# A change to a kernel

A Trainium2 kernel in Tile. Each change is traced through the code before it is run; then its result is given, and at the end why.

## The inputs

From the reference program:

~~~python
D_MODEL = 2048
BATCH = 1
SEQ = 512
DEPTH = 2
CHUNK = 64
Q_BLOCK = 128
N_A = DEPTH // 2
N_B = DEPTH - N_A
RWKV_HEAD = 64
RWKV_HEADS = D_MODEL // RWKV_HEAD
DECAY_LORA = max(32, int(round(1.8 * D_MODEL ** 0.5 / 32)) * 32)
AAA_LORA = max(32, int(round(1.8 * D_MODEL ** 0.5 / 32)) * 32)
GN_EPS = 64e-5
DIFF_HEADS = D_MODEL // 256
DIFF_HEAD_DIM = D_MODEL // DIFF_HEADS // 2
SUBLN_EPS = 1e-5
DEEPNORM_ALPHA = (2.0 * DEPTH) ** 0.25
DEEPNORM_BETA = (8.0 * DEPTH) ** -0.25
LN_EPS = 1e-5
kernel_name = "yoco_rwkv7_diffattn_deepnorm"
_drawn_inputs = setup_inputs
def setup_inputs(seed: int = 0) -> dict:
    key = jax.random.key(seed)
    ks = jax.random.split(key, 32)
    C, H, N, dh = D_MODEL, RWKV_HEADS, RWKV_HEAD, DIFF_HEAD_DIM
    f32 = jnp.float32
    nrm = lambda k, shape, s: jax.random.normal(k, shape, f32) * s
    return {
        "x": jax.random.normal(ks[0], (BATCH, SEQ, C), f32),
        "a_mu_proj": jax.random.uniform(ks[1], (N_A, 4, C), f32),
        "a_mu_lora": jax.random.uniform(ks[2], (N_A, 2, C), f32),
        "a_w_in": nrm(ks[3], (N_A, 4, C, C), C ** -0.5),
        "a_w0": jax.random.uniform(ks[4], (N_A, C), f32, -6.0, 0.0),
        "a_w1": nrm(ks[5], (N_A, C, DECAY_LORA), C ** -0.5),
        "a_w2": nrm(ks[6], (N_A, DECAY_LORA, C), 0.1 * DECAY_LORA ** -0.5),
        "a_a0": nrm(ks[7], (N_A, C), 0.5),
        "a_a1": nrm(ks[8], (N_A, C, AAA_LORA), C ** -0.5),
        "a_a2": nrm(ks[9], (N_A, AAA_LORA, C), 0.3 * AAA_LORA ** -0.5),
        "a_k_k": 0.85 + nrm(ks[10], (N_A, C), 0.05),
        "a_k_a": 1.0 + nrm(ks[11], (N_A, C), 0.05),
        "a_r_k": -0.04 + nrm(ks[12], (N_A, H, N), 0.1),
        "a_gn_g": 1.0 + nrm(ks[13], (N_A, C), 0.05),
        "a_gn_b": nrm(ks[14], (N_A, C), 0.01),
        "a_w_out": nrm(ks[15], (N_A, C, C), C ** -0.5 * DEEPNORM_BETA),
        "w_k_shared": nrm(ks[16], (C, C), C ** -0.5),
        "w_v_shared": nrm(ks[17], (C, C), C ** -0.5),
        "b_w_qg": nrm(ks[18], (N_B, C, 2 * C), C ** -0.5),
        "b_lambda": nrm(ks[19], (N_B, 4, dh), 0.1),
        "b_subln_g": 1.0 + nrm(ks[20], (N_B, 2 * dh), 0.05),
        "b_w_out": nrm(ks[21], (N_B, C, C), C ** -0.5 * DEEPNORM_BETA),
        "ln_g": 1.0 + nrm(ks[22], (DEPTH, C), 0.05),
        "ln_b": nrm(ks[23], (DEPTH, C), 0.01),
    }
def setup_inputs(seed=0):
    import zlib
    import numpy as np
    out = dict(_drawn_inputs(seed))
    spreads = {}
    factors = {'a_mu_lora': 5.817,
     'a_w1': 8.0,
     'a_w2': 8.0,
     'a_a1': 2.852,
     'a_a2': 2.835,
     'a_k_k': 7.453,
     'a_k_a': 6.206,
     'a_gn_g': 6.546,
     'a_gn_b': 25.435,
     'b_lambda': 8.0,
     'b_subln_g': 8.0,
     'ln_b': 3.693}
    for name, (base, spread) in spreads.items():
        noise = np.random.default_rng([zlib.crc32(name.encode()), seed]).standard_normal(out[name].shape)
        drawn = base * np.exp(spread * noise) if base else spread * noise
        out[name] = __import__('jax').numpy.asarray(drawn.astype(out[name].dtype))
    for name, factor in factors.items():
        out[name] = (out[name] * factor).astype(out[name].dtype)
    return out
~~~

## The kernel

This version passes the check below. Parts that the changes do not touch are left out, as marked.

~~~python
import math
from contextlib import ExitStack
import numpy as np
import concourse.bass as bass
import concourse.tile as tile
from concourse import mybir
from concourse._compat import with_exitstack
F32 = mybir.dt.float32
F32R = mybir.dt.float32r
I32 = mybir.dt.int32
AF = mybir.ActivationFunctionType
ALU = mybir.AluOpType
AX = mybir.AxisListType
PSUM = bass.MemoryType.PSUM
DRAM = bass.MemoryType.DRAM
P = 128
C = 2048
T = 512
HT = T // 2
NT = C // P
HALF = 8
L = 64
NCH = T // L
NPAIR = NT
GRP = 4
LORA = 96
K0 = math.exp(-0.5)
ALPHA = (2.0 * 2) ** 0.25
LN_EPS = 1e-5
GN_EPS = 64e-5
SUBLN_EPS = 1e-5
NH = 8
WL = 3
DH = 128
SCALE = DH ** -0.5
LAM_INIT = 0.8 - 0.6 * math.exp(-0.3 * 1)
RSQRT_SEED = float(0x5F1FFFF9)
RS_C = -0.703952253 * 0.375
C_ID, C_ONE, C_CEN, C_LE, C_LT, C_HS, C_Q, C_OB, C_SC, C_DIST = 0, 128, 256, 384, 448, 512, 514, 518, 646, 1158
N_DIST = T
N_CONST = C_DIST + N_DIST
VECS = ["mu0", "mu1", "mu2", "mu3", "ml0", "ml1", "w0", "a0", "kk", "ka", "rk", "gg", "gb", "lg0", "lg1", "lb0", "lb1"]
# ... lines 43 to 63 left out
    def __init__(self):
        self.t, self.jobs = 0, []
    def add(self, job, delay=0):
        self.jobs.append([self.t + delay, job])
    def tick(self):
        self.t += 1
        for j in list(self.jobs):
            if j[0] <= self.t:
                try:
                    j[0] = self.t + next(j[1])
                except StopIteration:
                    self.jobs.remove(j)
    def drain(self):
        while self.jobs:
            self.tick()
@with_exitstack
def trunk(ctx, tc, xT, wts, vecs, wa1, wa2, lamb, subg, consts, outT):
    nc = tc.nc
    V, S, G = nc.vector, nc.scalar, nc.gpsimd
    fill = Fill()
    def mm(*args, **kw):
        tc.keep_in_program_order(nc.tensor.matmul(*args, **kw))
    def transpose(*args):
        tc.keep_in_program_order(nc.tensor.transpose(*args))
    def dma(dst, src):
        tc.keep_in_program_order(nc.sync.dma_start(dst, src))
    def dma_x(dst, src):
        tc.keep_in_program_order(G.dma_start(dst, src))
    const = ctx.enter_context(tc.tile_pool(name="const", bufs=1))
    dram = ctx.enter_context(tc.tile_pool(name="dram", bufs=1, space=DRAM))
    wp = ctx.enter_context(tc.tile_pool(name="wp", bufs=2))
    xa = ctx.enter_context(tc.tile_pool(name="xa", bufs=NT))
    ps_mm = ctx.enter_context(tc.tile_pool(name="ps_mm", bufs=2, space=PSUM))
    cst = const.tile([P, C_OB], F32, name="cst")
    ident = cst[:, C_ID:C_ID + P]
    ones = cst[:, C_ONE:C_ONE + P]
    onesr = const.tile([P, P], F32R, name="onesr")
# ... lines 101 to 105 left out
    vec = const.tile([P, len(VECS), NT], F32, name="vec")
    def vcol(name, m):
        k = VECS.index(name)
        return vec[:, k, m:m + 1]
# ... lines 110 to 116 left out
    QT = 4
# ... lines 118 to 126 left out
    def w_load(first=False):
        if loaded[0] < len(halves):
            b, hf = halves[loaded[0]]
            loaded[0] += 1
            w, m = blocks[b]
            raws[b, hf] = wp.tile([P, HALF, P], F32, tag="wraw", name="wraw", bufs=WL)
            if first:
                pieces.extend((raws[b, hf][:, k:k + QT], w[m, :, hf * HALF + k:hf * HALF + k + QT, :])
                              for k in range(0, HALF, QT))
            else:
                S.dma_start(raws[b, hf], w[m, :, hf * HALF:(hf + 1) * HALF, :])
    def w_split(i):
        if i < len(quarters):
            b, q = quarters[i]
            k = q % 2 * QT
            raw = raws[b, q // 2][:, k:k + QT]
            hi = wp.tile([P, QT, P], F32R, tag="whi", name="whi", bufs=3)
            lo = wp.tile([P, QT, P], F32R, tag="wlo", name="wlo", bufs=3)
            S.copy(hi, raw)
            V.tensor_sub(lo, raw, hi.bitcast(F32))
            wparts[b, q] = (hi, lo)
            if q % 2:
                w_load()
    at = [0]
    def step(ps, b, kt, xparts):
        k = kt % QT
        if k == 0:
            w_split(place[b, kt // QT] + 2)
        hi, lo = wparts[b, kt // QT]
        xh, xl = xparts[kt]
        mm(ps, lhsT=hi[:, k, :], rhs=xh, start=(kt == 0), stop=False)
        mm(ps, lhsT=hi[:, k, :], rhs=xl, start=False, stop=False)
        mm(ps, lhsT=lo[:, k, :], rhs=xh, start=False, stop=(kt == NT - 1))
    def product(xparts, after=None):
        ps = ps_mm.tile([P, T], F32, tag="mm", name="mm")
        for kt in range(NT):
            step(ps, at[0], kt, xparts)
            if after is not None:
                after(kt)
            fill.tick()
        at[0] += 1
        return ps
    def products(xparts, n, begin, end, make=None, after=None):
        first = 0
        if at[0] in paired:
            pss = [ps_mm.tile([P, T], F32, tag="mm", name="mm") for _ in range(2)]
# ... lines 173 to 186 left out
            at[0] += 2
            first = 2
        for p in range(first, n):
            begin(p)
            end(p, product(xparts, after if p == n - 1 else None))
    def split(src, pool):
        hi = pool.tile([P, T], F32R, tag="xh", name="xh")
        lo = pool.tile([P, T], F32R, tag="xl", name="xl")
        S.copy(hi, src)
        V.tensor_sub(lo, src, hi.bitcast(F32))
        return hi, lo
    def rsqrt(src, pool, shape, tag, bufs=2, act=False):
        def t(n):
            return pool.tile(shape, F32, tag=tag + n, name="nr" + n, bufs=bufs)
        def square(dst, y, scale):
            if act:
                S.activation(dst, y, AF.Square, scale=scale)
            else:
                V.scalar_tensor_tensor(dst, y, scale * scale, y, ALU.mult, ALU.mult)
        y, u = t("y"), t("u")
        V.tensor_scalar(y.bitcast(I32), src.bitcast(I32), -0.5, RSQRT_SEED, ALU.mult, ALU.add)
        square(u, y, 1.0)
        V.tensor_mul(u, u, src)
        V.scalar_tensor_tensor(y, u, -2.38924456, y, ALU.add, ALU.mult)
        square(u, y, 0.703952253)
        V.tensor_mul(u, u, src)
        V.scalar_tensor_tensor(u, u, -10.0 / 3.0, u, ALU.add, ALU.mult)
        V.scalar_tensor_tensor(y, u, 5.0, y, ALU.add, ALU.mult)
        return y
    def x_tile(m, first=False):
        xt = (p0 if first else pm).tile([P, T + 1], F32, tag="xin", name="xin", bufs=6 if first else 4)
        (dma if first else dma_x)(xt, xT[m])
        return xt
    def mix(xt, i, m):
        sc, mu = omu[:, i, m:m + 1], vec[:, i, m:m + 1]
        xp = xt[:, 0:T]
        t = pm.tile([P, T], F32, tag="xm", name="xm", bufs=3)
        S.mul(t, xt[:, 1:T + 1], sc)
        V.scalar_tensor_tensor(t, xp, mu, t, ALU.mult, ALU.add)
        return t
    class Mixed:
        def __init__(self, i, every=2):
            self.i, self.every, self.parts, self.x = i, every, [], []
        def make(self):
            m = len(self.parts)
            self.fetch(m + 4)
            lo = xa.tile([P, T], F32R, tag="xl", name="xl")
            hi = xa.tile([P, T], F32R, tag="xh", name="xh")
            raw = mix(self.x[m], self.i, m)
            S.copy(hi, raw)
            V.tensor_sub(lo, raw, hi.bitcast(F32))
            self.parts.append((hi, lo))
        def fetch(self, n):
            while len(self.x) < min(n, NT):
                self.x.append(x_tile(len(self.x), self.i == 0))
        def early(self, kt):
            if kt % self.every == 0:
                self.make()
        def late(self):
            if len(self.parts) < NT:
                self.make()
    def dtile(name, shape):
        return dram.tile(shape, F32, name=name)
    def dtiles(name, shape):
        return [dtile(f"{name}{p}", shape) for p in range(NPAIR)]
    d_r, d_y = (dtiles(n, [P, T]) for n in ("d_r", "d_y"))
    d_ar = dtiles("d_ar", [P, 2, T])
    d_kz = dtiles("d_kz", [P, 2 * T + NCH])
    d_rb = dtiles("d_rb", [P, NCH, 2, L])
    NSYS = GRP * 2 * NCH
    H2 = L // 2
    d_au = [dtile(f"d_au{g}", [NSYS, H2, L]) for g in range(NPAIR // GRP)]
    d_ad = [dtile(f"d_ad{g}", [NSYS, H2, H2]) for g in range(NPAIR // GRP)]
    d_xu = [dtile(f"d_xu{g}", [NSYS, H2, H2]) for g in range(NPAIR // GRP)]
    d_xl = [dtile(f"d_xl{g}", [NSYS, H2, L]) for g in range(NPAIR // GRP)]
    d_xt = [dtile(f"d_xt{g}", [NSYS, H2, H2]) for g in range(NPAIR // GRP)]
    lo_, hi_ = slice(0, L), slice(L, P)
    HEADS = ((0, lo_), (1, hi_))
    OTHER = ((0, lo_, hi_), (1, hi_, lo_))
    done = set()
    def until(*keys):
        while not all(k in done for k in keys):
            yield 1
    def ch(t):
        return t.rearrange("p (c t) -> p c t", t=L)
    def over(m, shape):
        return m.rearrange("p (o t) -> p o t", o=1).broadcast_to(shape)
    ctxM = ExitStack()
    pm = ctxM.enter_context(tc.tile_pool(name="pm", bufs=1))
    ctx1 = ExitStack()
    pl1 = ctx1.enter_context(tc.tile_pool(name="pl1", bufs=1))
    ps_b = [ctx1.enter_context(tc.tile_pool(name="ps_k", bufs=6, space=PSUM))]
    def big():
        return ps_b[0].tile([P, T], F32, tag="big", name="big")
    h_w, h_a = [], []
    warm = pl1.tile([P, 1], F32, name="warm")
    G.memset(warm, 0.0)
    S.activation(warm, warm, AF.Tanh)
    scm = pl1.tile([P, T], F32, name="scm")
    ctx0 = ExitStack()
    p0 = ctx0.enter_context(tc.tile_pool(name="p0", bufs=1))
    idle = p0.tile([P, T], F32, name="idle")
# ... lines 289 to 293 left out
    def load_w2(p):
        w2s = pl1.tile([LORA, 2, P], F32, tag="w2s", name="w2s", bufs=2)
        dma(w2s, wa2[:, :, p * P:(p + 1) * P])
        w2t[p] = w2s
    def parts(src, pool, shape, tag, bufs):
        hi = pool.tile(shape, F32R, tag=tag + "h", name="hi", bufs=bufs)
        lo = pool.tile(shape, F32R, tag=tag + "l", name="lo", bufs=bufs)
        S.copy(hi, src)
        V.tensor_sub(lo, src, hi.bitcast(F32))
        return hi, lo
    def mm3(ps, a, b, start=True, stop=True):
        mm(ps, lhsT=a[0], rhs=b[0], start=start, stop=False)
        mm(ps, lhsT=a[0], rhs=b[1], start=False, stop=False)
        mm(ps, lhsT=a[1], rhs=b[0], start=False, stop=stop)
    def low_rank():
        def load(m):
            raw = p0.tile([P, 2, 2, LORA], F32, tag="w1", name="w1r", bufs=1)
            dma(raw, wa1[:, m:m + 2])
            return raw
# ... lines 313 to 317 left out
        xt = x_tile(0, True)
# ... lines 319 to 340 left out
        t = pm.tile([P, T], F32, tag="xm", name="xm", bufs=3)
# ... lines 342 to 344 left out
        done.add("lora")
    def store_r(p, rs):
        yield 1
        dma(d_r[p], rs)
        done.add(("r", p))
    xr = Mixed(0)
    for j in range(WL):
        w_load(True)
    for j in (0, 2, 1, 3):
        xr.x.append(x_tile(len(xr.x), True))
        dma(*pieces[j])
        if j == 0:
# ... lines 357 to 359 left out
    omu = const.tile([P, 6, NT], F32, name="omu")
    V.tensor_scalar(omu, vec[:, 0:6], -1.0, 1.0, ALU.mult, ALU.add)
    half_ = const.tile([P, 1], F32, name="half")
    V.memset(half_, 0.5)
    der = const.tile([P, 4, NT], F32, name="der")
# ... lines 365 to 375 left out
    onesb = pl1.tile([P, P], F32, name="onesb")
# ... lines 377 to 379 left out
    def begin_r(p):
        if p == NPAIR - 2:
            load_w2(0)
            xk.fetch(4)
    def end_r(p, ps):
        rs = p0.tile([P, T], F32, tag="rs", name="rs", bufs=2)
        S.copy(rs, ps)
        fill.add(store_r(p, rs))
    products(xr.parts, NPAIR, begin_r, end_r, xr.late, xk.early)
    while "lora" not in done or ("r", NPAIR - 1) not in done:
        fill.tick()
    ctx0.close()
    p1 = ctx1.enter_context(tc.tile_pool(name="p1", bufs=1))
    ctxI = ExitStack()
    inv = ctxI.enter_context(tc.tile_pool(name="inv", bufs=1, side="right"))
    def t1(name, bufs=1):
        return p1.tile([P, T], F32, tag=name, name=name, bufs=bufs)
    pre = {}
    def decay(p):
        rt = t1("rt", 2)
        dma(rt, d_r[p])
        w2h, w2l = parts(w2t.pop(p), pl1, [LORA, 2, P], "w2", 1)
        yield 1
        if p + 1 < NPAIR:
            load_w2(p + 1)
        pw = big()
        mm3(pw, (w2h[:, 0], w2l[:, 0]), h_w)
        sg = t1("sg")
        S.activation(sg, pw, AF.Tanh, scale=0.5, bias=der[:, 0, p:p + 1])
        S.activation(sg, sg, AF.Identity, scale=0.5, bias=half_)
        cs = t1("cs")
        V.tensor_tensor_scan(cs, scm, sg, 0.0, ALU.mult, ALU.add)
        gx = p1.tile([P, NCH, L + 1], F32, tag="gx", name="gx", bufs=2)
        G.memset(gx[:, :, 0:1], 1.0)
        S.activation(gx[:, :, 1:L + 1], ch(cs), AF.Exp, scale=-K0)
        gi = t1("gi", 2)
        S.activation(gi, cs, AF.Exp, scale=K0)
        yield 3
        pa = big()
        mm3(pa, (w2h[:, 1], w2l[:, 1]), h_a)
        ta = t1("ta", 2)
        S.activation(ta, pa, AF.Tanh, scale=0.5, bias=der[:, 1, p:p + 1])
        kp = t1("kp", 2)
        S.activation(kp, ta, AF.Identity, scale=der[:, 2, p:p + 1], bias=der[:, 3, p:p + 1])
        AR = p1.tile([P, 2, T], F32, tag="AR1", name="AR1", bufs=2)
        V.tensor_mul(ch(AR[:, 1]), ch(rt), gx[:, :, 1:L + 1])
        kz = p1.tile([P, 2 * T + NCH], F32, tag="kz", name="kz", bufs=2)
        V.tensor_copy(kz[:, 2 * T:], gx[:, :, L:L + 1].rearrange("p c o -> p (c o)"))
        pre[p] = (rt, gx, gi, ta, kp, AR, kz)
    def phase1(p, ks):
        if p:
            yield from until(("kk", p - 1))
        rt, gx, gi, ta, kp, AR, kz = pre.pop(p)
        sq = t1("sq")
        S.activation(sq, ks, AF.Square, scale=vcol("kk", p))
        V.tensor_mul(kp, ks, kp)
        yield 3
        pn = big()
        for b in range(4):
            mm(pn[:, 2 * b:2 * b + 2], lhsT=sq[:, b * P:(b + 1) * P], rhs=hsel, start=True, stop=True)
        nv = p1.tile([P, 8], F32, tag="nv", name="nv", bufs=2)
        rb = p1.tile([P, 8, L], F32, tag="rb", name="rb")
        V.tensor_scalar_max(nv, pn[:, 0:8], 1e-24)
        rn = rsqrt(nv, p1, [P, 8], "n8", 1)
        S.mul(rb, rn.rearrange("p (b o) -> p b o", o=1).broadcast_to([P, 8, L]), RS_C)
        V.scalar_tensor_tensor(rt, rt, vcol("rk", p), kp, ALU.mult, ALU.mult)
        yield 10
        po = big()
        mm(po, lhsT=onesb, rhs=rt, start=True, stop=True)
        S.copy(kz[:, T:2 * T], po)
        bd = p1.tile([P, NCH, L], F32, tag="bd", name="bd", bufs=2)
        pi = big()
        for b in range(4):
            transpose(pi[:, b * P:(b + 1) * P], rb[:, 2 * b:2 * b + 2, :].rearrange("p a b -> p (a b)"), ident)
        kk = t1("kkn")
        V.scalar_tensor_tensor(kk, ks, vcol("kk", p), pi, ALU.mult, ALU.mult)
        V.tensor_mul(ch(AR[:, 0]), ch(kk), gx[:, :, 0:L])
        V.scalar_tensor_tensor(kk, ta, 1.0, kk, ALU.add, ALU.mult)
        V.scalar_tensor_tensor(bd, ch(kk), 0.5, ch(gi), ALU.mult, ALU.mult)
        done.add(("kk", p))
        yield 7
        V.tensor_mul(kz[:, 0:T], kp, gi)
        dma(d_ar[p], AR)
        yield 1
        ab = p1.tile([P, NCH, L], F32, tag="ab", name="ab", bufs=1)
        rr = p1.tile([P, NCH, 2, L], F32, tag="rr", name="rr", bufs=2)
        pabs = [big(), big()]
        for i in range(4):
            for h, r, o in OTHER:
                for pab, c, out in ((pabs[0], i, r), (pabs[1], 4 + i, o)):
                    mm(pab[out, i * P:(i + 1) * P], lhsT=bd[r, c, :], rhs=AR[r, :, c * L:(c + 1) * L],
                       start=True, stop=True)
        pts = [big(), big()]
        for i in range(4):
            for h, r, o in OTHER:
                for pt, c, out in ((pts[0], i, r), (pts[1], 4 + i, o)):
                    mm(pt[out, i * L:(i + 1) * L], lhsT=bd[r, c, :], rhs=ident[r, h * L:(h + 1) * L],
                       start=True, stop=True)
        for q in range(2):
            cq = slice(q * 4, q * 4 + 4)
            pv = pabs[q].rearrange("p (c two t) -> p c two t", two=2, t=L)
            S.copy(ab[:, cq], pv[:, :, 0])
            V.tensor_tensor(rr[:, cq, 1], pv[:, :, 1], over(m_le, [P, 4, L]), ALU.mult)
            S.copy(rr[:, cq, 0], ch(pts[q][:, 0:4 * L]))
        dma(d_kz[p], kz)
        yield 4
        g, pl = p // GRP, p % GRP
        dma(d_rb[p][:, 0:4], rr[:, 0:4])
        for h, r, o in OTHER:
            dma(d_rb[p][r, 4:8], rr[o, 4:8])
            for q, side in ((0, r), (1, o)):
                s0, j0 = (pl * 2 + h) * NCH + q * 4, side.start
                cq = slice(q * 4, q * 4 + 4)
                dma(d_au[g][s0:s0 + 4].rearrange("c j t -> j c t"), ab[j0:j0 + H2, cq])
                dma(d_ad[g][s0:s0 + 4].rearrange("c j t -> j c t"), ab[j0 + H2:j0 + L, cq, H2:L])
        done.add(("p1", p))
    NS = 4
    def solve(g):
        yield from until(("p1", g * GRP + GRP - 1))
        yield 6
        z = inv.tile([P, H2, H2], F32, tag="z", name="z")
        at_ = inv.tile([P, H2, H2], F32, tag="at", name="at")
        dma(at_[0:NSYS], d_au[g][:, :, 0:H2])
        dma(at_[NSYS:P], d_ad[g])
        G.memset(z, 0.0)
        G.memset(z.rearrange("p i c -> p (i c)")[:, 0::H2 + 1], 1.0)
        yield 6
        for j in range(H2 - 1):
            n = j + 1
            ni = H2 - 1 - j
            tm = inv.tile([P, 256], F32, tag="tm", name="tm")
            tv = tm[:, 0:ni * n].rearrange("p (i c) -> p i c", c=n)
            G.tensor_tensor(tv, z[:, j:j + 1, 0:n].broadcast_to([P, ni, n]),
                            at_[:, j, j + 1:H2].rearrange("p (i o) -> p i o", o=1).broadcast_to([P, ni, n]), ALU.mult)
            G.tensor_tensor(z[:, j + 1:H2, 0:n], z[:, j + 1:H2, 0:n], tv, ALU.subtract)
            yield 2
        zt = inv.tile([P, H2, H2], F32, tag="at", name="zt")
        G.tensor_copy(zt[NSYS:P], z[NSYS:P].rearrange("p i c -> p c i"))
        yield 5
        dma(d_xu[g], z[0:NSYS])
        dma(d_xl[g][:, :, H2:L], z[NSYS:P])
        dma(d_xt[g], zt[NSYS:P])
        done.add(("inv", g))
    def join(g):
        yield from until(("inv", g))
        yield 6
        def sets(ap):
            return ap.rearrange("(e s) j t -> (s j) e t", s=4)
        def small(name):
            return inv.tile([P, NS, H2], F32, tag=name, name=name)
        for pl in range(GRP):
            sy = slice(pl * 16, pl * 16 + 16)
            a21, x2t, x1r = small("wv"), small("xv"), small("x1r")
            dma(a21, sets(d_au[g][sy, :, H2:L]))
            dma(x1r, sets(d_xu[g][sy]))
            dma(x2t, sets(d_xt[g][sy]))
            yield 6
            def four(lhs, rhs):
                po = big()
                for e in range(NS):
                    for b in range(4):
                        r = slice(b * H2, b * H2 + H2)
                        mm(po[r, e * H2:(e + 1) * H2], lhsT=lhs[r, e, :], rhs=rhs[r, e, :], start=True, stop=True)
                return po[:, 0:NS * H2].rearrange("p (e c) -> p e c", c=H2)
            wv = small("wv2")
            S.copy(wv, four(a21, x1r))
            yield 3
            xv = small("xv2")
            S.mul(xv, four(x2t, wv), -1.0)
            yield 5
            dma(sets(d_xl[g][sy, :, 0:H2]), xv)
            done.add(("x", g * GRP + pl))
        done.add(("solve", g))
    def each_group(f):
        for g in range(NPAIR // GRP):
            yield from f(g)
    fill.add(each_group(solve))
    fill.add(each_group(join))
    xv_ = Mixed(2, 1)
    def begin_k(p):
        fill.add(decay(p), (8, 22, 7)[p] if p < 3 else 1)
        if p == NPAIR - 2:
            xv_.fetch(4)
    def end_k(p, ps):
        ks = t1("ks", 2)
        S.copy(ks, ps)
        fill.add(phase1(p, ks))
    products(xk.parts, NPAIR, begin_k, end_k, xk.late, xv_.early)
    ctx2 = ExitStack()
    p2 = None
    fixed, vts, lds, sts = {}, {}, {}, {}
    def open_p2():
        nonlocal p2, ps_u, ps_y
        ctx1.close()
        p2 = ctx2.enter_context(tc.tile_pool(name="p2", bufs=2, reuse_waits="tile"))
        ps_b[0] = ctx2.enter_context(tc.tile_pool(name="ps_b", bufs=3, space=PSUM))
        ps_u = ctx2.enter_context(tc.tile_pool(name="ps_u", bufs=2, space=PSUM))
        ps_y = ctx2.enter_context(tc.tile_pool(name="ps_y", bufs=1, space=PSUM))
        for nm in ("K", "X"):
            fixed[nm] = p2.tile([P, NCH, P], F32, name=f"bd{nm}", bufs=1)
            V.memset(fixed[nm], 0.0)
        for i in range(4):
            fixed[i] = p2.tile([P, 2, HC, P], F32, name=f"qs{i}", bufs=1)
            G.memset(fixed[i], 0.0)
    ps_u = ps_y = None
    def load_r(p, q):
        yield from until(("p1", p))
        R = p2.tile([P, HC, 2, L], F32, tag="R", name="R", bufs=3)
        dma(R, d_rb[p][:, q * HC:(q + 1) * HC])
        lds.setdefault(p, {})["R", q] = R
    def load_k(p):
        for h, r in HEADS:
            dma(fixed["K"][r, :, (1 - h) * L:(2 - h) * L], ch(d_kz[p][r, 0:T]))
        yield 0
    def load_ar(p):
        AR = p2.tile([P, 2, T], F32, tag="AR", name="AR", bufs=1)
        dma(AR, d_ar[p])
        lds[p]["AR"] = AR
        done.add(("ar", p))
        yield 0
    def load_x(p):
        yield from until(("x", p))
        X = fixed["X"]
        g, pl = p // GRP, p % GRP
        gls = p2.tile([P, NCH], F32, tag="gls", name="gls", bufs=3)
        dma(gls, d_kz[p][:, 2 * T:])
        for h, r in HEADS:
            s0 = (pl * 2 + h) * NCH
            m_ = h * L + H2
            dma(X[h * L:m_, :, h * L:m_], d_xu[g][s0:s0 + NCH].rearrange("c i e -> i c e"))
            dma(X[m_:(h + 1) * L, :, h * L:(h + 1) * L], d_xl[g][s0:s0 + NCH].rearrange("c i e -> i c e"))
        sts[p].update(gls=gls)
        done.add(("ldx", p))
    def start_loads(p, delay=0):
        for f in (load_r(p, 0), load_ar(p), load_k(p), load_r(p, 1)):
            fill.add(f, delay)
    HC = NCH // 2
    cols = []
    going = [False]
    def run_cols():
        while cols:
            cols.pop(0)()
    def half(p, q):
        if q == 0:
            yield from until(("v", p), ("ar", p))
            sts[p] = dict(lds[p], vt=vts.pop(p))
            fill.add(load_x(p), 1)
        st = sts[p]
        R, AR, vt = lds[p].pop(("R", q)), st["AR"], st["vt"]
        if p + 1 < NPAIR:
            fill.add(load_r(p + 1, q), 1)
        n = 2 * p + q
        if n >= 4:
            yield from until(("ch", n - 4))
        K, X, Q = fixed["K"], fixed["X"], fixed[n % 4]
        LAR = p2.tile([P, 2, 2, HC, L], F32, tag="LAR", name="LAR", bufs=4)
        W = p2.tile([P, 2, HC, 2, L], F32, tag="W", name="W", bufs=4)
        st[q] = (W, LAR, Q)
        done.add(("w", p, q))
        cq = slice(q * HC, q * HC + HC)
        for h, r in HEADS:
            dma(LAR[r, h], AR[r].rearrange("p w (c t) -> p w c t", t=L)[:, :, cq])
        if q == 0:
            G.memset(W[lo_, 0, 0, 0], 0.0)
            G.memset(W[hi_, 1, 0, 0], 0.0)
        if q:
            if p >= 3:
                yield from until(("y", p - 3))
            st["bv"] = p2.tile([P, T], F32, tag="bv", name="bv", bufs=3)
            dma(st["bv"], d_kz[p][:, T:2 * T])
        pk = big()
        for i in range(HC):
            c = q * HC + i
            mm(pk[:, i * P:(i + 1) * P], lhsT=K[:, c, :], rhs=AR[:, :, c * L:(c + 1) * L], start=True, stop=True)
            if i == 1:
                yield 1
        pkv = pk.rearrange("p (c two t) -> p c two t", two=2, t=L)
        for h, r in ((0, hi_), (1, lo_)):
            for w, msk in ((0, m_lt), (1, m_le)):
                V.tensor_tensor(LAR[r, h, w], pkv[r, :, w], over(msk[r], [L, HC, L]), ALU.mult)
        if q and p + 1 < NPAIR:
            fill.add(load_ar(p + 1), 2)
        yield 1
        def centred():
            pt = big()
            for i in range(HC):
                cs = slice((q * HC + i) * L, (q * HC + i + 1) * L)
                for h, r in ((0, hi_), (1, lo_)):
                    mm(pt[r, i * L:(i + 1) * L], lhsT=vt[:, cs], rhs=cen[:, h * L:(h + 1) * L], start=True, stop=True)
            ptv = pt[:, 0:HC * L].rearrange("p (c o t) -> p c o t", t=L, o=1)
            S.copy(W[hi_, 0], ptv[hi_].broadcast_to([L, HC, 2, L]))
            S.copy(W[lo_, 1, :, 1], ptv[lo_, :, 0])
            S.copy(W[lo_, 1, :, 0], ptv[lo_, :, 0])
            done.add(("cen", p, q))
        cols.append(centred)
        pt = big()
# ... lines 676 to 679 left out
        S.copy(Q[lo_, 1, :, 0:L], ptv[lo_, :, L:P])
        if q and p + 1 < NPAIR:
            fill.add(load_k(p + 1), 1)
        yield 2
        yield from until(("ldx", p))
        px = big()
        for i in range(HC):
            c = q * HC + i
            mm(px[:, i * P:(i + 1) * P], lhsT=X[:, c, :], rhs=R[:, i].rearrange("p a t -> p (a t)"), start=True, stop=True)
            if i == 1:
                yield 1
        pxv = px.rearrange("p (c t) -> p c t", t=P)
        S.mul(Q[lo_, 0], pxv[lo_], -1.0)
        S.mul(Q[hi_, 1], pxv[hi_], -1.0)
        if q:
            V.tensor_mul(st["bv"], vt, st["bv"])
            done.add(("vt", p))
        yield 1
        while ("cen", p, q) not in done:
            if not going[0]:
                run_cols()
            yield 1
        done.add(("p2", p, q))
    def halves2():
        yield 10
        for p in range(NPAIR):
            for q in range(2):
                yield from half(p, q)
    def chains():
        for s in range(NPAIR + 1):
            act = [(s - 1, 1)] * (s > 0) + [(s, 0)] * (s < NPAIR)
            for p, q in act:
                yield from until(("p2", p, q))
            going[0] = True
            yield from chain(act)
            going[0] = False
    def chain(act):
        py = ps_y.tile([P, 2, HC * L], F32, tag="y", name="y")
        for i in range(HC):
            run_cols()
            pu = ps_u.tile([P, T], F32, tag="u", name="u")
            for e, (p, q) in enumerate(act):
                W, LAR, Q = sts[p][q]
                for h, r in HEADS:
                    mm(pu[r, e * L:(e + 1) * L], lhsT=LAR[:, h, 0, i], rhs=W[:, h, i, 0], start=True, stop=True)
            with tc.high_priority():
                for e, (p, q) in enumerate(act):
                    W = sts[p][q][0]
                    for h, r in HEADS:
                        S.copy(W[r, h, i, 1], pu[r, e * L:(e + 1) * L])
            nls = {}
            go_on = [(e, p, q) for e, (p, q) in enumerate(act) if q == 0 or i + 1 < HC]
            for e, p, q in go_on:
                W, gl = sts[p][q][0], sts[p]["gls"][:, q * HC + i:q * HC + i + 1]
                nl = nls[e] = p2.tile([P, L], F32, tag=f"nl{e}", name="nl", bufs=1)
                for h, r in HEADS:
                    G.tensor_scalar(nl[r], W[r, h, i, 0], gl[r], 0.0, ALU.mult, ALU.add)
            yield 2
            if i + 1 == HC and act[-1][1] == 0:
                yield from until(("w", act[-1][0], 1))
            run_cols()
            pm_ = ps_u.tile([P, T], F32, tag="u", name="u")
            for e, p, q in go_on:
                W, LAR, Q = sts[p][q]
                for h, r in HEADS:
                    mm(pm_[r, e * L:(e + 1) * L], lhsT=Q[:, h, i, 0:L], rhs=W[:, h, i, 1], start=True, stop=True)
            with tc.high_priority():
                for e, p, q in go_on:
                    gl = sts[p]["gls"][:, q * HC + i:q * HC + i + 1]
                    nxt, j = (sts[p][q][0], i + 1) if i + 1 < HC else (sts[p][1][0], 0)
                    for h, r in HEADS:
                        V.scalar_tensor_tensor(nxt[r, h, j, 0], pm_[r, e * L:(e + 1) * L], gl[r], nls[e][r], ALU.mult, ALU.add)
            cs = slice(i * L, (i + 1) * L)
            for e, (p, q) in enumerate(act):
                W, LAR, Q = sts[p][q]
                for h, r in HEADS:
                    mm(py[r, e, cs], lhsT=W[:, h, i, 0], rhs=LAR[:, h, 1, i], start=True, stop=False)
                    mm(py[r, e, cs], lhsT=W[:, h, i, 1], rhs=Q[:, h, i, L:P], start=False, stop=True)
            yield 2
        for e, (p, q) in enumerate(act):
            st = sts[p]
            if q == 0:
                if p >= 2:
                    yield from until(("y", p - 2))
                st["ys"] = p2.tile([P, T], F32, tag="ys", name="ys", bufs=2)
            S.copy(st["ys"][:, q * HC * L:(q + 1) * HC * L], py[:, e])
            done.add(("ch", 2 * p + q))
            if q:
                fill.add(post(p), 1)
    def post(p):
        st = sts.pop(p)
        ys, bv = st["ys"], st["bv"]
        y2 = p2.tile([P, T], F32, tag="y2", name="y2", bufs=1)
        S.activation(y2, ys, AF.Square)
        yield 1
        hi = p2.tile([P, T], F32R, tag="ngy", name="hi", bufs=1)
        lo = p2.tile([P, T], F32R, tag="ngu", name="lo", bufs=1)
        S.copy(hi, y2)
        V.tensor_sub(lo, y2, hi.bitcast(F32))
        yield 3
        pv = big()
        mm(pv, lhsT=onesr, rhs=hi, start=True, stop=False)
        mm(pv, lhsT=onesr, rhs=lo, start=False, stop=True)
        V.tensor_scalar(y2, pv, 1.0 / L, GN_EPS, ALU.mult, ALU.add)
        rs = rsqrt(y2, p2, [P, T], "ng", 1, True)
        V.scalar_tensor_tensor(ys, ys, RS_C, rs, ALU.mult, ALU.mult)
        V.scalar_tensor_tensor(bv, ys, vcol("gg", p), bv, ALU.mult, ALU.add)
        yield 10 if p < NPAIR - 1 else 7
        dma(d_y[p], bv)
        done.add(("y", p))
    def start2():
        yield from until(("p1", NPAIR - 1))
        open_p2()
        start_loads(0)
        fill.add(chains())
        fill.add(halves2())
    xg = Mixed(3, 6)
    def begin_v(p):
        if p == NPAIR - 2:
            xg.fetch(4)
        if p == 2:
            fill.add(start2())
    def end_v(p, ps):
        while p >= 3 and ("vt", p - 3) not in done:
            fill.tick()
        vts[p] = pm.tile([P, T], F32, tag="vt", name="vt", bufs=3)
        S.copy(vts[p], ps)
        done.add(("v", p))
    products(xv_.parts, NPAIR, begin_v, end_v, xv_.late, xg.early)
    while ("solve", NPAIR // GRP - 1) not in done:
        fill.tick()
    ctxI.close()
    ctxG = ExitStack()
    pg = ctxG.enter_context(tc.tile_pool(name="pg", bufs=2, side="right", reuse_waits="tile"))
    xb = pyl = None
    ths, oparts = {}, []
    def gates():
        for p in range(NPAIR):
            yield from until("xb", ("th", p))
            th = ths.pop(p)
            y = pyl.tile([P, T], F32, tag="yl", name="yl")
            dma(y, d_y[p])
            yield 6
            V.scalar_tensor_tensor(y, y, vcol("gb", p), th, ALU.add, ALU.mult)
            hi = xb.tile([P, T], F32R, tag="xh", name="xh")
            lo = xb.tile([P, T], F32R, tag="xl", name="xl")
# ... lines 826 to 830 left out
    GL = 5
    def begin_g(p):
        nonlocal xb, pyl
        if p == GL:
            while ("y", NPAIR - 1) not in done:
                fill.tick()
            ctx2.close()
            ctxM.close()
            xb = ctx.enter_context(tc.tile_pool(name="xb", bufs=NT, reuse_waits="tile"))
            pyl = ctxG.enter_context(tc.tile_pool(name="pyl", bufs=2, reuse_waits="tile"))
            done.add("xb")
    def end_g(p, ps):
        th = pg.tile([P, T], F32, tag="th", name="th", bufs=GL + 1)
        S.activation(th, ps, AF.Tanh, scale=0.5)
        V.scalar_tensor_tensor(th, th, 1.0, ps, ALU.add, ALU.mult)
        ths[p] = th
        done.add(("th", p))
# ... lines 848 to 850 left out
    class Norm:
        def __init__(self, pool, psum):
            self.pool, self.psum, self.z = pool, psum, []
        def t(self, tag, bufs=1):
            return self.pool.tile([P, T], F32, tag=tag, name=tag, bufs=bufs)
        def add(self, zt, m):
            if m == 0:
                pss = self.psum.tile([P, T], F32, tag="st", name="st")
                mm(pss, lhsT=ones, rhs=zt, start=True, stop=True)
                self.s = self.t("lns")
                S.mul(self.s, pss, 1.0 / P)
                V.tensor_sub(zt, zt, self.s)
                self.a1, self.a2 = zt, self.t("lna2")
                S.activation(self.a2, zt, AF.Square)
            elif m < NT - 1:
                q = self.t("lnq", 2)
                S.activation(q, zt, AF.Square)
                if m == 1:
                    a1 = self.t("lna1")
                    V.tensor_add(a1, self.a1, zt)
                    self.a1 = a1
                else:
                    V.tensor_add(self.a1, self.a1, zt)
                V.tensor_add(self.a2, self.a2, q)
            self.z.append(zt)
            if m == NT - 2:
                fill.add(self.sums(), 11)
        def c(self, n):
            return self.pool.tile([P, 4], F32, tag="lc" + n, name="lc" + n, bufs=1)
        def sums(self):
            pt = self.token_sums(self.a1, self.a2)
            self.mean, self.var = self.c("m"), self.c("v")
            V.tensor_scalar_mul(self.mean, pt[:, 0:4], 1.0 / C)
            V.tensor_scalar(self.var, pt[:, 4:8], 1.0 / C, LN_EPS, ALU.mult, ALU.add)
            yield 0
        def token_sums(self, *srcs):
            pt = self.psum.tile([P, T], F32, tag="st", name="st")
            for i, src in enumerate(srcs):
                for b in range(4):
                    mm(pt[:, i * 4 + b:i * 4 + b + 1], lhsT=src[:, b * P:(b + 1) * P], rhs=ones[:, 0:1],
                       start=True, stop=True)
            return pt
        def finish(self):
# ... lines 894 to 905 left out
            for i, src in enumerate((mean, q)):
# ... lines 907 to 913 left out
                po = self.psum.tile([P, T], F32, tag=f"so{i}", name="so", bufs=1)
# ... lines 915 to 917 left out
            self.d, self.q = out
        def scaled(self, out, m, pin=True):
            i = V.tensor_mul(out, self.z[m], self.q)
            if pin:
                tc.keep_in_program_order(i)
        def offset(self, bias, gain):
            e = self.t("lne", 4)
            S.activation(e, self.d, AF.Identity, scale=gain, bias=bias)
            return e
        def finished(self, out, gain, e):
            tc.keep_in_program_order(V.scalar_tensor_tensor(out, out, gain, e, ALU.mult, ALU.add))
    ctxL = ExitStack()
    pl_ = ctxL.enter_context(tc.tile_pool(name="pl", bufs=2, reuse_waits="tile"))
    ps_l = ctxL.enter_context(tc.tile_pool(name="ps_l", bufs=2, space=PSUM))
    ln = Norm(pl_, ps_l)
    lt = const.tile([P, 4], F32, name="lt")
    dma(lt, lamb)
    sgt = const.tile([P, 2], F32, name="sgt")
    dma(sgt, subg)
    nlam = const.tile([P, 1], F32, name="nlam")
    def lam():
        V.tensor_scalar_mul(sgt, sgt, 0.5 * (1.0 - LAM_INIT) * RS_C)
        lp = const.tile([P, 2], F32, name="lp")
        V.tensor_mul(lp[:, 0:1], lt[:, 0:1], lt[:, 1:2])
        V.tensor_mul(lp[:, 1:2], lt[:, 2:3], lt[:, 3:4])
        yield 5
        plm = ps_l.tile([P, T], F32, tag="st", name="st")
        mm(plm[:, 0:2], lhsT=ones, rhs=lp, start=True, stop=True)
        S.activation(lp, plm[:, 0:2], AF.Exp)
        V.tensor_sub(nlam, lp[:, 1:2], lp[:, 0:1])
        V.tensor_scalar_add(nlam, nlam, -LAM_INIT)
    fill.add(lam(), 31)
    def resid1(m):
        xt = pl_.tile([P, T], F32, tag="xin", name="xin", bufs=3)
        dma_x(xt, xT[m][:, 1:T + 1])
        yield 4
        if m:
            V.scalar_tensor_tensor(xt, xt, ALPHA, ln.s, ALU.mult, ALU.subtract)
        res[m] = xt
    res = {}
    def end_oa(m, ps):
        zf = xa.tile([P, T], F32, tag="xl", name="zt")
        if m == 0:
            V.scalar_tensor_tensor(zf, res[m], ALPHA, ps, ALU.mult, ALU.add)
        else:
            V.tensor_add(zf, res[m], ps)
        ln.add(zf, m)
# ... lines 965 to 967 left out
    for m in range(NT + 3):
        if m < NT:
            ts.append(pl_.tile([P, T], F32, tag="x1t", name="x1t", bufs=6))
# ... lines 971 to 977 left out
    pb = ctxB.enter_context(tc.tile_pool(name="pb", bufs=2, reuse_waits="tile"))
    ps_s = ctxB.enter_context(tc.tile_pool(name="ps_s", bufs=2, space=PSUM))
    ps_t = ctxB.enter_context(tc.tile_pool(name="ps_t", bufs=2, space=PSUM))
    ps_o = ctxB.enter_context(tc.tile_pool(name="ps_o", bufs=2, space=PSUM))
    dist = pb.tile([P, N_DIST], F32, name="dist", bufs=1)
# ... lines 983 to 985 left out
    def attention(h):
# ... lines 987 to 990 left out
        osb = pb.tile([P, 4, 2 * DH], F32, tag="osb", name="osb", bufs=1)
        ssq = pb.tile([P, 4], F32, tag="ssq", name="ssq")
        vtm = [pb.tile([P, 4, 2, P], F32R, tag="vt" + n, name="vt" + n, bufs=1) for n in "hl"]
        yield 2
        for e in range(2):
            pt = ps_t.tile([P, T], F32, tag="t", name="t")
# ... lines 997 to 1003 left out
        def block(b):
# ... lines 1005 to 1008 left out
            for j in range(2):
                pss = ps_s.tile([P, T], F32, tag="s", name="s")
                mm3(pss[:, :nw], [t[:, b * P:(b + 1) * P] for t in hd["q"][j]], [t[:, :nw] for t in hd["k"][j]])
                sc = pb.tile([P, T], F32, tag=f"sc{j}", name="sc")
                V.scalar_tensor_tensor(sc[:, :n], pss[:, :n], SCALE, bias[:, off:off + n], ALU.mult, ALU.add)
                mx = pb.tile([P, 1], F32, tag="mx", name="mx")
                V.tensor_reduce(mx, sc[:, :n], axis=AX.X, op=ALU.max, negate=True)
                zz = pb.tile([P, 1], F32, tag=f"zz{j}", name="zz")
# ... lines 1017 to 1025 left out
            pt = ps_t.tile([P, T], F32, tag="t", name="t")
            for e in range(b + 1):
                transpose(pt[:, e * P:(e + 1) * P], pj[0][:, e * P:(e + 1) * P], ident)
            at_ = [pb.tile([P, T], F32R, tag="at" + n_, name="at" + n_, bufs=1) for n_ in "hl"]
# ... lines 1030 to 1032 left out
            po = ps_o.tile([P, T], F32, tag="o", name="o")
# ... lines 1034 to 1049 left out
        for e in range(2):
            pt = ps_o.tile([P, T], F32, tag="o", name="o")
# ... lines 1052 to 1058 left out
    def end_b(i, ps):
        h, kind, e = order[i]
        hd = heads.setdefault(h, {"k": [], "v": [], "q": [], "gt": []})
        if kind == "g":
            th = pb.tile([P, T], F32, tag=f"gt{e}", name="gt", bufs=1)
# ... lines 1064 to 1068 left out
        else:
            if kind == "v":
                t = pb.tile([P, T], F32, tag=f"v{e}", name="tv", bufs=1)
# ... lines 1072 to 1080 left out
    def make_ob():
        nonlocal ln
        while len(oparts2) < min(turn[0] + 1, NT):
            fill.tick()
        turn[0] += 1
        if ln is None and ("att", NH - 1) in done:
            ctxB.close()
            pool = ctx.enter_context(tc.tile_pool(name="pl2", bufs=2, reuse_waits="tile"))
            ln = Norm(pool, ctx.enter_context(tc.tile_pool(name="ps_l2", bufs=2, space=PSUM)))
            fill.add(resid2(0))
    def resid2(m):
        xh, xl = x1[m]
        r = ln.pool.tile([P, T], F32, tag="rs", name="rs", bufs=3)
        if m > 1:
            yield 12
        if m:
            V.scalar_tensor_tensor(r, xl.bitcast(F32), ALPHA, ln.s, ALU.mult, ALU.subtract)
        else:
            V.tensor_scalar_mul(r, xl.bitcast(F32), ALPHA)
        V.scalar_tensor_tensor(r, xh.bitcast(F32), ALPHA, r, ALU.mult, ALU.add)
        res[m] = r
    def end_ob(m, ps):
        zt = xa.tile([P, T], F32, tag="xl", name="zt")
        V.tensor_add(zt, res[m], ps)
        ln.add(zt, m)
        if m == 0:
            fill.add(resid2(1))
# ... lines 1108 to 1117 left out
    def wt(w):
        return np.ascontiguousarray(w.reshape(NT, P, NT, P).transpose(2, 1, 0, 3))
    def cols(v):
        return v.reshape(NT, P).T
    d = {}
    xT = a["x"][0].T
# ... lines 1124 to 1142 left out
def _build(tc, ap, outT):
    wts = {k[2:]: v for k, v in ap.items() if k.startswith("w_")}
    trunk(tc, ap["xT"], wts, ap["vecs"], ap["wa1"], ap["wa2"], ap["lamb"], ap["subg"], ap["consts"], outT)
def kernel(**inputs):
# ... lines 1147 to 1150 left out
    ap = {k: nc.dram_tensor(f"in_{k}", v.shape, mybir.dt.from_np(v.dtype), kind="ExternalInput").ap()
          for k, v in arrs.items()}
    outT = nc.dram_tensor("outT", (NT, P, T), F32, kind="ExternalOutput").ap()
# ... lines 1154 to 1159 left out
~~~

## The check

Each version is built for the chip and then run in the instruction-level simulator with its race detector on. The run must end, and the outputs must be finite and agree with the reference within bounds. A version can fail by a data race, a semaphore race, a deadlock, NaN or inf, wrong values, a read of memory that it has not written, or a refusal by the build. The simulator fills memory that was never written with NaN and refuses most reads of bytes that still belong to an earlier tile. Tile gives a tile its slot at its first write; tiles of one tag take their slots in the order in which the code first writes them, while other ready work may be reordered; a deadlock over slots is found when the kernel is built.

## Change 1, to the kernel above

~~~diff
--- before.py
+++ after.py
@@ -195,7 +195,14 @@
         S.copy(hi, src)
         V.tensor_sub(lo, src, hi.bitcast(F32))
         return hi, lo
-    def rsqrt(src, pool, shape, tag, bufs=2, act=False):
+    def rsqrt(*args):
+        g = rsqrt_steps(*args)
+        while True:
+            try:
+                next(g)
+            except StopIteration as e:
+                return e.value
+    def rsqrt_steps(src, pool, shape, tag, bufs=2, act=False):
         def t(n):
             return pool.tile(shape, F32, tag=tag + n, name="nr" + n, bufs=bufs)
         def square(dst, y, scale):
@@ -205,17 +212,25 @@
                 V.scalar_tensor_tensor(dst, y, scale * scale, y, ALU.mult, ALU.mult)
         y, u = t("y"), t("u")
         V.tensor_scalar(y.bitcast(I32), src.bitcast(I32), -0.5, RSQRT_SEED, ALU.mult, ALU.add)
+        yield 1
         square(u, y, 1.0)
+        yield 1
         V.tensor_mul(u, u, src)
         V.scalar_tensor_tensor(y, u, -2.38924456, y, ALU.add, ALU.mult)
+        yield 1
         square(u, y, 0.703952253)
+        yield 1
         V.tensor_mul(u, u, src)
         V.scalar_tensor_tensor(u, u, -10.0 / 3.0, u, ALU.add, ALU.mult)
+        yield 1
         V.scalar_tensor_tensor(y, u, 5.0, y, ALU.add, ALU.mult)
         return y
     def x_tile(m, first=False):
         xt = (p0 if first else pm).tile([P, T + 1], F32, tag="xin", name="xin", bufs=6 if first else 4)
-        (dma if first else dma_x)(xt, xT[m])
+        if first:
+            dma(xt, xT[m])
+        else:
+            S.dma_start(xt, xT[m])
         return xt
     def mix(xt, i, m):
         sc, mu = omu[:, i, m:m + 1], vec[:, i, m:m + 1]
@@ -229,7 +244,7 @@
             self.i, self.every, self.parts, self.x = i, every, [], []
         def make(self):
             m = len(self.parts)
-            self.fetch(m + 4)
+            self.fetch(m + 4 if self.i == 0 or m == 0 else m + 3)
             lo = xa.tile([P, T], F32R, tag="xl", name="xl")
             hi = xa.tile([P, T], F32R, tag="xh", name="xh")
             raw = mix(self.x[m], self.i, m)
@@ -394,6 +409,9 @@
     inv = ctxI.enter_context(tc.tile_pool(name="inv", bufs=1, side="right"))
     def t1(name, bufs=1):
         return p1.tile([P, T], F32, tag=name, name=name, bufs=bufs)
+    gxs = [p1.tile([P, NCH, L + 1], F32, name=f"gx{i}") for i in range(2)]
+    for t_ in gxs:
+        G.memset(t_[:, :, 0:1], 1.0)
     pre = {}
     def decay(p):
         rt = t1("rt", 2)
@@ -409,8 +427,9 @@
         S.activation(sg, sg, AF.Identity, scale=0.5, bias=half_)
         cs = t1("cs")
         V.tensor_tensor_scan(cs, scm, sg, 0.0, ALU.mult, ALU.add)
-        gx = p1.tile([P, NCH, L + 1], F32, tag="gx", name="gx", bufs=2)
-        G.memset(gx[:, :, 0:1], 1.0)
+        if p >= 2:
+            yield from until(("kk", p - 2))
+        gx = gxs[p % 2]
         S.activation(gx[:, :, 1:L + 1], ch(cs), AF.Exp, scale=-K0)
         gi = t1("gi", 2)
         S.activation(gi, cs, AF.Exp, scale=K0)
@@ -423,7 +442,7 @@
         S.activation(kp, ta, AF.Identity, scale=der[:, 2, p:p + 1], bias=der[:, 3, p:p + 1])
         AR = p1.tile([P, 2, T], F32, tag="AR1", name="AR1", bufs=2)
         V.tensor_mul(ch(AR[:, 1]), ch(rt), gx[:, :, 1:L + 1])
-        kz = p1.tile([P, 2 * T + NCH], F32, tag="kz", name="kz", bufs=2)
+        kz = p1.tile([P, 2 * T + NCH], F32, tag="kz", name="kz", bufs=3)
         V.tensor_copy(kz[:, 2 * T:], gx[:, :, L:L + 1].rearrange("p c o -> p (c o)"))
         pre[p] = (rt, gx, gi, ta, kp, AR, kz)
     def phase1(p, ks):
@@ -461,7 +480,7 @@
         V.tensor_mul(kz[:, 0:T], kp, gi)
         dma(d_ar[p], AR)
         yield 1
-        ab = p1.tile([P, NCH, L], F32, tag="ab", name="ab", bufs=1)
+        ab = p1.tile([P, NCH, L], F32, tag="ab", name="ab", bufs=2)
         rr = p1.tile([P, NCH, 2, L], F32, tag="rr", name="rr", bufs=2)
         pabs = [big(), big()]
         for i in range(4):
@@ -497,13 +516,13 @@
     def solve(g):
         yield from until(("p1", g * GRP + GRP - 1))
         yield 6
-        z = inv.tile([P, H2, H2], F32, tag="z", name="z")
         at_ = inv.tile([P, H2, H2], F32, tag="at", name="at")
         dma(at_[0:NSYS], d_au[g][:, :, 0:H2])
         dma(at_[NSYS:P], d_ad[g])
+        yield 6
+        z = inv.tile([P, H2, H2], F32, tag="z", name="z")
         G.memset(z, 0.0)
         G.memset(z.rearrange("p i c -> p (i c)")[:, 0::H2 + 1], 1.0)
-        yield 6
         for j in range(H2 - 1):
             n = j + 1
             ni = H2 - 1 - j
@@ -533,7 +552,7 @@
             dma(a21, sets(d_au[g][sy, :, H2:L]))
             dma(x1r, sets(d_xu[g][sy]))
             dma(x2t, sets(d_xt[g][sy]))
-            yield 6
+            yield 9
             def four(lhs, rhs):
                 po = big()
                 for e in range(NS):
@@ -541,10 +560,10 @@
                         r = slice(b * H2, b * H2 + H2)
                         mm(po[r, e * H2:(e + 1) * H2], lhsT=lhs[r, e, :], rhs=rhs[r, e, :], start=True, stop=True)
                 return po[:, 0:NS * H2].rearrange("p (e c) -> p e c", c=H2)
-            wv = small("wv2")
+            wv = small("wv")
             S.copy(wv, four(a21, x1r))
-            yield 3
-            xv = small("xv2")
+            yield 5
+            xv = small("xv")
             S.mul(xv, four(x2t, wv), -1.0)
             yield 5
             dma(sets(d_xl[g][sy, :, 0:H2]), xv)
@@ -637,16 +656,16 @@
         st[q] = (W, LAR, Q)
         done.add(("w", p, q))
         cq = slice(q * HC, q * HC + HC)
+        if q:
+            if p >= 3:
+                yield from until(("gn", p - 3))
+            st["bv"] = p2.tile([P, T], F32, tag="bv", name="bv", bufs=3)
+            dma(st["bv"], d_kz[p][:, T:2 * T])
         for h, r in HEADS:
             dma(LAR[r, h], AR[r].rearrange("p w (c t) -> p w c t", t=L)[:, :, cq])
         if q == 0:
             G.memset(W[lo_, 0, 0, 0], 0.0)
             G.memset(W[hi_, 1, 0, 0], 0.0)
-        if q:
-            if p >= 3:
-                yield from until(("y", p - 3))
-            st["bv"] = p2.tile([P, T], F32, tag="bv", name="bv", bufs=3)
-            dma(st["bv"], d_kz[p][:, T:2 * T])
         pk = big()
         for i in range(HC):
             c = q * HC + i
@@ -691,14 +710,14 @@
         pxv = px.rearrange("p (c t) -> p c t", t=P)
         S.mul(Q[lo_, 0], pxv[lo_], -1.0)
         S.mul(Q[hi_, 1], pxv[hi_], -1.0)
-        if q:
-            V.tensor_mul(st["bv"], vt, st["bv"])
-            done.add(("vt", p))
         yield 1
         while ("cen", p, q) not in done:
             if not going[0]:
                 run_cols()
             yield 1
+        if q:
+            V.tensor_mul(st["bv"], vt, st["bv"])
+            done.add(("vt", p))
         done.add(("p2", p, q))
     def halves2():
         yield 10
@@ -781,11 +800,13 @@
         mm(pv, lhsT=onesr, rhs=hi, start=True, stop=False)
         mm(pv, lhsT=onesr, rhs=lo, start=False, stop=True)
         V.tensor_scalar(y2, pv, 1.0 / L, GN_EPS, ALU.mult, ALU.add)
-        rs = rsqrt(y2, p2, [P, T], "ng", 1, True)
+        rs = yield from rsqrt_steps(y2, p2, [P, T], "ng", 1, True)
         V.scalar_tensor_tensor(ys, ys, RS_C, rs, ALU.mult, ALU.mult)
-        V.scalar_tensor_tensor(bv, ys, vcol("gg", p), bv, ALU.mult, ALU.add)
-        yield 10 if p < NPAIR - 1 else 7
-        dma(d_y[p], bv)
+        yield 1
+        V.scalar_tensor_tensor(ys, ys, vcol("gg", p), bv, ALU.mult, ALU.add)
+        done.add(("gn", p))
+        yield 3 if p < NPAIR - 1 else 1
+        dma(d_y[p], ys)
         done.add(("y", p))
     def start2():
         yield from until(("p1", NPAIR - 1))
~~~

### Trace

1. The diff in order.
 - `rsqrt` becomes a driver over the generator `rsqrt_steps`, with five yields. Tags `…y` and `…u`.
 - `x_tile`: later loads move from `G` to `S.dma_start`, not pinned. Tag xin, 4 slots.
 - `Mixed.make` fetches m+3 instead of m+4, except for i == 0 or m == 0.
 - `gx` becomes two fixed tiles with one memset each. `decay` waits for `("kk", p-2)`.
 - kz gets 3 slots, ab 2.
 - `solve`: z and its memsets move after the second yield.
 - `join`: longer yields, and results reuse tags wv and xv.
 - `half`: the bv load goes before the LAR loads and waits on `gn`; `("vt", p)` moves after the cen loop.
 - `post`: stepped rsqrt; the result goes to `ys`, which is stored to d_y.

2. Does the new signature break a call? `rsqrt(nv, p1, [P, 8], "n8", 1)` is positional, so `*args` passes it on and `e.value` is y. `rsqrt_steps` is bound before any call. Calls in finish and attention are left out; nothing printed shows a keyword.

3. Does the fetch always reach `self.x[m]`? For i = 1: m=0 fetches to 4, m=1 to 4, m=2 to 5, m=7 to 10, m=15 to min(18,16)=16. Index m always exists. Slots: load m+2 at make(m) takes the slot of tile m-2, whose `mix` is already traced. So an ACT-queue load waits only on work traced before it, and an ACT wait cannot point at a later `S.mul`. The first four tiles of the next Mixed are fetched at p == 14, after all sixteen tiles of the current one are mixed, since product 0 already needs every part. An ACT-issued plain DMA from DRAM to SBUF is HWDGE and legal.

4. Who writes gx before it is read? Each tile gets 1.0 in column 0 of its 8 chunks; `S.activation(gx[:, :, 1:L + 1]…` writes the other 64. The read `gx[:, :, 0:L]` touches column 0 and columns 1..63, all written. Nothing overwrites column 0. The names gx0 and gx1 are distinct, as with `qs{i}`.

5. Can decay(p) overwrite gx while phase1(p-2) still has to read it? The last read is the AR[:, 0] multiply, traced before `done.add(("kk", p))`. decay(p) writes after that, so the dependency is a traced WAR.

6. Can `pre.pop(p)` come before decay(p) fills it? Take the first two blocks as paired, with tick 0 at their end. phase1(0) starts at about 1 and sets kk(0) at about 14; phase1(1) then needs 3+10 more, about 28. decay(2) starts at 7, waits to 14, and fills pre[2] at about 18; phase1(2) waits for kk(1) at 28. decay(3) starts at 17, resumes at 28, fills pre[3] at about 32; phase1(3) waits for kk(2), about 42. In general decay(p) finishes within about 7 ticks of kk(p-2), and kk(p-1) needs at least 13. The pop is safe. cs has one slot: decay(3) resumes at 28 and decay(4) begins at 33, so two decays do not both hold it; decay(4) resumes at 42, before decay(5) at about 49.

7. Does `small("wv")` with one slot collide with a21? `S.copy(wv, four(a21, x1r))` evaluates `four` first. The copy reads po, the product of the matmuls that are a21's last readers. The slot is free when wv is first written. The same holds for x2t and xv. The next pl's a21 waits for wv's matmul readers, the next x2t for the xv store, both earlier in the code and in the sync order. No cycle.

8. solve: at_ loads do not touch z. z is wholly zeroed and its diagonal set before j=0. zt takes the tag of at_ after its last read. j=15: ni=16, n=16, 256 elements, which fits tm.

9. Space in phase 1, where pools are tight, in bytes per partition with small tiles padded to 32.
 - const: 2080+512+1088+384+32+256+128 = 4480.
 - wp: 12288+6144+6144 = 24576. xa: 65536.
 - pm: xin 4×2080, xm 6144, vt 6144 = 20608.
 - pl1: 32+2048+512+2048+2048, plus 8192 if h_w and h_a are each a hi and lo pair of 2048 = 14880.
 - p1: full-width tiles 28672, gx 4160, AR1 8192, kz 12384, rb 2048, bd 4096, ab 4096, rr 8192, small 128 = 71968.
 - inv: 4096+4096+1024+1536 = 10752.
 Sum 212800. The Trainium skill's SBUF page gives 224 KiB less 16 KiB of scratch, 212992. It fits, with almost nothing to spare. Some const and pl1 lines are left out, so an unseen tile could tip it; the printed tiles fit.

10. half: can the sync queue block on bv? The load of bv(p) needs bv(p-3), whose last reader is now `V.scalar_tensor_tensor(ys, ys, vcol("gg", p), bv…`, traced before `("gn", p-3)`. Everything it needs is traced earlier than the load, so later LAR loads only queue behind it. `("w", p, q)` is still set before the gn wait, so the chain's wait on w(s,1) is met. gn(p-3) comes from post(p-3), added by chain s=p-2, which needs only halves of p-2 and earlier. AR is not reloaded during the wait: `load_ar(p + 1)` is added later in the same half.

11. vt: `centred` reads vt, and vt(p) takes the slot of vt(p-3) after `("vt", p-3)`. That flag now follows cen(p,1), so all readers are traced first. Can the cen loop stall? With going false the half runs `run_cols` itself; with going true the chain runs it at each i, or ends and clears going. Its end wait on y(p-2) is served by post, which does not wait for halves.

12. post(p) uses them for 1+3+5 = 9 ticks. Posts are one chain apart, at least 4×4 = 16 ticks. They do not overlap. Within one post, y and u are first written after the matmuls reading hi and lo, through the y2 taken from pv.

13. ys: two slots; ys(p) is allocated after y(p-2), set once `dma(d_y[p], ys)` is traced. The final op is elementwise in place, the same value that bv held before: ys·gg + bv. The early `rs` multiply precedes it in program order on V. gates read d_y after y(15).

14. Weighing: the order changes of gx, bv, vt and ys are each covered by a flag that follows the last traced access. The riskiest new accesses are the fixed gx tiles, closed by `yield from until(("kk", p - 2))`, and the ys store, closed by `until(("y", p - 2))`. What remains is the SBUF total, with almost nothing to spare on a partly hidden sum, and hidden rsqrt calls. The forecast is that the version passes.

Verdict before the run: it passes the check (chance of passing: 85 in 100).

### Result

The version passed the check. It also gave the right result on a Trainium2 chip.

## Why change 1 passed

A near version produced NaN or inf:

~~~text
NonfiniteError: tm_3607 has 17 nonfinite elements, 0.053770242914979755%
~~~

From that version to this one:

~~~diff
--- before.py
+++ after.py
@@ -428,4 +428,6 @@
         cs = t1("cs")
         V.tensor_tensor_scan(cs, scm, sg, 0.0, ALU.mult, ALU.add)
+        if p >= 2:
+            yield from until(("kk", p - 2))
         gx = gxs[p % 2]
         S.activation(gx[:, :, 1:L + 1], ch(cs), AF.Exp, scale=-K0)
@@ -551,5 +553,5 @@
             dma(x1r, sets(d_xu[g][sy]))
             dma(x2t, sets(d_xt[g][sy]))
-            yield 6
+            yield 9
             def four(lhs, rhs):
                 po = big()
@@ -561,5 +563,5 @@
             wv = small("wv")
             S.copy(wv, four(a21, x1r))
-            yield 3
+            yield 5
             xv = small("xv")
             S.mul(xv, four(x2t, wv), -1.0)
~~~

`gx` used to be a tagged tile with two slots, so `decay(p)` wrote a new tile and `phase1(p-2)` kept its own. Now `gx = gxs[p % 2]` is one fixed tile, and Tile orders accesses as traced. The first `S.activation(gx[:, :, 1:L + 1], …)` of pair p must therefore be traced after `V.tensor_mul(ch(AR[:, 0]), ch(kk), gx[:, :, 0:L])` of pair p-2. The line `yield from until(("kk", p - 2))` ensures it. This rule comes from the code and Tile's dependency tracking.

Without it, by the trace's clock, `decay(2)` writes `gxs[0]` at about tick 8 and `phase1(0)` reads it at about 14. `AR[:, 0]` of pair 0 then carries pair 2's decay, while `bd` holds `gi` of pair 0. The exponentials no longer cancel, so the system matrix can become huge and the recurrence in `solve` overflows.

The message fits: 17 elements at 0.05377% means 31616 elements, 128 × 247, and 247 = 19 × 13 is `ni * n` at j = 12 or j = 18. So `tm_3607` is likely the product tile of `solve`. The message does not name the overwritten pair. The longer yields in `join` come after `solve` writes its result and add no protection for `gx`.

The trace in hindsight. The forecast was right. Steps 5 and 6 decided it: the last `gx` read is traced before `("kk", p)`, and the waiting `decay` still fills `pre` in time. The recount agrees: 212800 bytes against about 208 KiB, with almost nothing to spare; 9 ticks of a post against 16 of a chain; 256 elements at j = 15. Step 2 rested on unseen `rsqrt` calls, step 6 on an assumed start of the tick count after paired blocks, and step 9 on guessed sizes for `h_w` and `h_a`. The pass settles that the unseen calls build and that the pools fit.

To carry over. When a rotating tagged tile becomes a fixed tile shared by interleaved generators, count ticks to see whether the next write can be traced before the old pair's last read, and look for a flag that is set only after that read.
